# A change to a kernel

A Trainium2 kernel in Tile. Each change is traced through the code before it is run; then its result is given, and at the end why.

## The inputs

From the reference program:

~~~python
D_MODEL = 1024
BATCH = 1
SEQ = 512
DEPTH = 2
DEC_BATCH = 1
DEC_SEQ = 256
PAST_LEN = 128
N_MIXERS = 2
N_ATTN_LAYERS = (DEPTH + 1) // 2
N_FNET_LAYERS = DEPTH // 2
DA_HEADS = 8
DA_HEAD_DIM = D_MODEL // DA_HEADS // 2
ROPE_THETA = 10000.0
Q_BLOCK = 128
FNET_GROUPS = 4
FNET_GROUP_DIM = D_MODEL // FNET_GROUPS
MEM_TOKENS = 256
XA_HEADS = 4
XA_HEAD_DIM = D_MODEL // XA_HEADS
D_FF = 2816
CONV_WIDTH = 3
NORM_EPS = 1e-6
SUBLN_EPS = 1e-5
kernel_name = "hybrid_diffattn_fnet_encoder"
_drawn_inputs = setup_inputs
def setup_inputs(seed: int = 0) -> dict:
    key = jax.random.key(seed)
    ks = jax.random.split(key, 28)
    D, F = D_MODEL, D_FF
    def w(k, shape, fan_in):
        return jax.random.normal(k, shape, jnp.float32) * (fan_in ** -0.5)
    def gain(k, shape):
        return 1.0 + 0.05 * jax.random.normal(k, shape, jnp.float32)
    return {
        "x_prompt": jax.random.normal(ks[0], (BATCH, SEQ, D), jnp.float32),
        "x_sample": jax.random.normal(ks[1], (DEC_BATCH, DEC_SEQ, D), jnp.float32),
        "mem_prompt": jax.random.normal(ks[2], (BATCH, MEM_TOKENS, D), jnp.float32),
        "mem_sample": jax.random.normal(ks[3], (DEC_BATCH, MEM_TOKENS, D), jnp.float32),
        "norm_mix_g": gain(ks[4], (DEPTH, D)),
        "norm_xattn_g": gain(ks[5], (DEPTH, D)),
        "norm_mem_g": gain(ks[6], (DEPTH, D)),
        "norm_ffn_g": gain(ks[7], (DEPTH, D)),
        "final_norm_g": gain(ks[8], (D,)),
        "attn_w_qkv": w(ks[9], (N_ATTN_LAYERS, D, 3 * D), D),
        "attn_lambda_q1": 0.1 * jax.random.normal(ks[10], (N_ATTN_LAYERS, DA_HEAD_DIM), jnp.float32),
        "attn_lambda_k1": 0.1 * jax.random.normal(ks[11], (N_ATTN_LAYERS, DA_HEAD_DIM), jnp.float32),
        "attn_lambda_q2": 0.1 * jax.random.normal(ks[12], (N_ATTN_LAYERS, DA_HEAD_DIM), jnp.float32),
        "attn_lambda_k2": 0.1 * jax.random.normal(ks[13], (N_ATTN_LAYERS, DA_HEAD_DIM), jnp.float32),
        "attn_subln_g": gain(ks[14], (N_ATTN_LAYERS, 2 * DA_HEAD_DIM)),
        "attn_w_o": w(ks[15], (N_ATTN_LAYERS, D, D), D),
        "fnet_w_in": w(ks[16], (N_FNET_LAYERS, D, D), D),
        "fnet_w_out": w(ks[17], (N_FNET_LAYERS, D, D), D),
        "xattn_w_q": w(ks[18], (DEPTH, D, D), D),
        "xattn_w_kv": w(ks[19], (DEPTH, D, 2 * D), D),
        "xattn_w_o": w(ks[20], (DEPTH, D, D), D),
        "ffn_w_up": w(ks[21], (DEPTH, D, 2 * F), D),
        "ffn_conv_w": w(ks[22], (DEPTH, CONV_WIDTH, F), CONV_WIDTH),
        "ffn_conv_b": 0.02 * jax.random.normal(ks[23], (DEPTH, F), jnp.float32),
        "ffn_w_down": w(ks[24], (DEPTH, F, D), F),
    }
def setup_inputs(seed=0):
    import zlib
    import numpy as np
    out = dict(_drawn_inputs(seed))
    spreads = {}
    factors = {'norm_xattn_g': 8.0, 'norm_mem_g': 6.307, 'attn_lambda_q1': 8.0, 'ffn_conv_b': 4.632}
    for name, (base, spread) in spreads.items():
        noise = np.random.default_rng([zlib.crc32(name.encode()), seed]).standard_normal(out[name].shape)
        drawn = base * np.exp(spread * noise) if base else spread * noise
        out[name] = __import__('jax').numpy.asarray(drawn.astype(out[name].dtype))
    for name, factor in factors.items():
        out[name] = (out[name] * factor).astype(out[name].dtype)
    return out
~~~

## The kernel

This version passes the check below. Parts that the changes do not touch are left out, as marked.

~~~python
import math
from contextlib import ExitStack, contextmanager
import concourse.bass as bass
import concourse.tile as tile
from concourse import mybir
from concourse.masks import make_identity
from concourse._compat import with_exitstack
F32 = mybir.dt.float32
F32R = mybir.dt.float32r
AF = mybir.ActivationFunctionType
ALU = mybir.AluOpType
AX = mybir.AxisListType
PSUM = bass.MemoryType.PSUM
P = 128
D = 1024
KC = D // P
SP_, SS_ = 512, 256
T = SP_ + SS_
M = 512
GROUPS = ((0, SP_), (SP_, SS_))
NTC = T // P
DFF = 2816
NFF = DFF // P
DA_HEADS = 8
XA_HEADS = 4
FG = 4
EPS = 1e-6
SUB_EPS = 1e-5
LAMBDA_INIT = 0.8 - 0.6 * math.exp(-0.3 * 0)
FF_BLOCKS = ((0, 6), (6, 12), (12, 17), (17, 22))
V_MIX, V_XAT, V_MEM, V_FFN = 0, 16, 32, 48
V_FIN = 64
V_SUB = 72
V_CW = 73
V_CB = V_CW + 2 * 3 * NFF
NVEC = V_CB + 2 * NFF
@with_exitstack
def trunk_kernel(ctx: ExitStack, tc: tile.TileContext, a: dict):
    nc = tc.nc
    f32 = lambda ap: ap.bitcast(F32)
    def move(out, in_):
        nc.sync.dma_start(out=f32(out), in_=f32(in_))
    cpool = ctx.enter_context(tc.tile_pool(name="cpool", bufs=1))
    wpool = ctx.enter_context(tc.tile_pool(name="wpool", bufs=1))
    pages = ctx.enter_context(tc.tile_pool(name="pages", bufs=1))
    small = ctx.enter_context(tc.tile_pool(name="small", bufs=1))
    ident = cpool.tile([P, P], F32, name="ident")
    make_identity(nc, ident)
    ones = cpool.tile([P, 1], F32, name="ones")
    nc.vector.memset(ones, 1.0)
    mhalf = cpool.tile([P, 4], F32, name="mhalf")
    nc.vector.memset(mhalf, -0.5)
    vec = cpool.tile([P, NVEC], F32, name="vec")
    nc.sync.dma_start(out=vec, in_=a["vec"])
    def col(c, n=1):
        return vec[:, c:c + n]
    def dram(name, shape):
        return tc.dram_tile(shape, F32, name=name)
    q_scr = dram("q_scr", [DA_HEADS, 2, 2, 64, T])
    k_scr = dram("k_scr", [DA_HEADS, 2, 2, 64, T])
    v_scr = dram("v_scr", [2, NTC, P, D])
    xk_scr = [dram(f"xk_scr{i}", [2, KC, P, M]) for i in range(2)]
    xv_scr = [dram(f"xv_scr{i}", [2, 4, P, D]) for i in range(2)]
    x_scr = {n: tc.dram_tile([KC, P, T], F32, name=f"x_scr{n}") for n in (1, 3, 4)}
    @contextmanager
    def banks(name, **counts):
        with tc.tile_pool(name=f"ps_{name}", bufs=1, space=PSUM, reuse_waits="tile") as pool:
            phase.append((pool, counts))
            yield
            phase.pop()
    phase = []
    def bank(tag, name):
        pool, counts = phase[-1]
        return pool.tile([P, 512], F32, tag=tag, name=name, bufs=counts[tag])
    def psg(name):
        return bank("g", name)
    def pss(name):
        return bank("s", name)
    def page(which, name):
        return pages.tile([P, T], F32R, tag=which, name=name, bufs=16)
    def load_w(src, k, n, name, pool_l=False):
        raw = wpool.tile([P, k, n], F32, tag="raw", name=f"r_{name}", bufs=2)
        nc.sync.dma_start(out=raw, in_=src)
        hi = wpool.tile([P, k, n], F32R, tag="whi", name=f"h_{name}", bufs=3)
        nc.scalar.copy(out=hi, in_=raw)
        lo = wpool.tile([P, k, n], F32R, tag="wlo", name=f"l_{name}", bufs=3)
        eng = nc.gpsimd if pool_l else nc.vector
        eng.tensor_tensor(out=lo, in0=raw, in1=f32(hi), op=ALU.subtract)
        return hi, lo
    def mm3(ps, w, x, first, last):
        (wh, wl), (xh, xl) = w, x
        nc.tensor.matmul(out=ps, lhsT=wh, rhs=xh, start=first, stop=False)
        nc.tensor.matmul(out=ps, lhsT=wh, rhs=xl, start=False, stop=False)
        nc.tensor.matmul(out=ps, lhsT=wl, rhs=xh, start=False, stop=last)
    def gemm(ps, w, acts, sl):
        n = len(acts)
        for kc in range(n):
            mm3(ps, (w[0][:, kc, :], w[1][:, kc, :]),
                (acts[kc][0][:, sl], acts[kc][1][:, sl]), kc == 0, kc == n - 1)
    def split(hi, lo, src):
        nc.scalar.copy(out=hi, in_=src)
        nc.vector.tensor_tensor(out=lo, in0=src, in1=f32(hi), op=ALU.subtract)
    def scaled_split(hi, lo, src, g):
        nc.scalar.activation(hi, src, AF.Copy, scale=g)
        nc.vector.scalar_tensor_tensor(out=lo, in0=src, scalar=g, in1=f32(hi),
                                       op0=ALU.mult, op1=ALU.subtract)
    class Stats:
        def __init__(self, name, width=T):
            self.name = name
            self.acc = small.tile([P, T], F32, tag="acc", name=f"acc_{name}", bufs=1)
            self.seen = set()
            self.rs = small.tile([P, NTC], F32, tag="rs", name=f"rs_{name}", bufs=3)
            self.n = 0
        def add(self, src, off, n):
            self.n += 1
            sl = slice(off, off + n)
            if off not in self.seen:
                self.seen.add(off)
                nc.scalar.activation(self.acc[:, sl], src, AF.Square)
                return
            sq = small.tile([P, 512], F32, tag="sq", name=f"sq_{self.name}{self.n}", bufs=2)
            nc.scalar.activation(sq[:, :n], src, AF.Square)
            nc.gpsimd.tensor_tensor(out=self.acc[:, sl], in0=self.acc[:, sl], in1=sq[:, :n],
                                    op=ALU.add)
        def finish(self, groups=GROUPS):
            for off, n in groups:
                j0, nj = off // P, n // P
                rstd(self.rs[:, j0:j0 + nj], self.acc, off, nj, D, EPS, f"{self.name}{off}")
            return self.rs
    def rstd(out, sq, off, nj, dim, eps, name):
        pt = pss(f"pt_{name}")
        for j in range(nj):
            nc.tensor.matmul(out=pt[:, j:j + 1], lhsT=sq[:, off + j * P:off + (j + 1) * P],
                             rhs=ones, start=True, stop=True)
        ms = small.tile([P, 4], F32, tag="ms", name=f"ms_{name}", bufs=4)
        nc.vector.tensor_scalar(out=ms[:, :nj], in0=pt[:, :nj], scalar1=1.0 / dim, scalar2=eps,
                                op0=ALU.mult, op1=ALU.add)
        nc.gpsimd.tensor_tensor(out=out, in0=ms[:, :nj], in1=mhalf[:, :nj], op=ALU.pow)
    def bcast_rows(ps, rs, nj):
        for j in range(nj):
            nc.tensor.transpose(out=ps[:, j * P:(j + 1) * P],
                                in_=rs[:, j:j + 1].broadcast_to([P, P]), identity=ident)
    def bcast_all(rs, pool, name, groups=GROUPS, tag="rbc", bufs=1, width=T):
        rb = pool.tile([P, width], F32, tag=tag, name=name, bufs=bufs)
        for off, n in groups:
            pb = pss(f"pb_{name}{off}")
            bcast_rows(pb, rs[:, off // P:(off + n) // P], n // P)
            nc.scalar.copy(out=rb[:, off:off + n], in_=pb[:, :n])
        return rb
    def new_acts(which, name):
        return [(page(which, f"{name}h{c}"), page(which, f"{name}l{c}")) for c in range(KC)]
    def mem_prepare(pool, layer, rbc_m):
        acts = []
        for c in range(KC):
            t = pool.tile([P, M], F32, tag="m5", name=f"mt{layer}_{c}", bufs=3)
            nc.sync.dma_start(out=t, in_=a["memT"][:, c, :])
            nc.vector.scalar_tensor_tensor(out=t, in0=t, scalar=col(V_MEM + 8 * layer + c),
                                           in1=rbc_m, op0=ALU.mult, op1=ALU.mult)
            hi = pool.tile([P, M], F32R, tag="mnh", name=f"mnh{layer}_{c}", bufs=KC)
            lo = pool.tile([P, M], F32R, tag="mnl", name=f"mnl{layer}_{c}", bufs=KC)
            nc.scalar.copy(out=hi, in_=t)
            nc.gpsimd.tensor_tensor(out=lo, in0=t, in1=f32(hi), op=ALU.subtract)
            acts.append((hi, lo))
        return acts
    def spill(pool, tag, bufs, ps, dst_hi, dst_lo, name, scale=None):
        n = ps.shape[-1]
        hi = pool.tile([P, 512], F32, tag=tag, name=f"sph_{name}", bufs=bufs)[:, :n].bitcast(F32R)
        lo = pool.tile([P, 512], F32, tag=tag, name=f"spl_{name}", bufs=bufs)[:, :n].bitcast(F32R)
        if scale is None:
            split(hi, lo, ps)
        else:
            scaled_split(hi, lo, ps, scale)
        move(dst_hi, hi)
        move(dst_lo, lo)
    def mem_kv(pool, layer, acts):
        for n in range(KC):
            w = load_w(a["xk"][layer, n], KC, P, f"xk{layer}_{n}", True)
            ps = psg(f"xk{layer}_{n}")
            gemm(ps, w, acts, slice(0, M))
            spill(pool, "m5", 3, ps, xk_scr[layer][0, n], xk_scr[layer][1, n], f"k{layer}_{n}")
        for cb in range(4):
            w2 = [load_w(a["xv"][layer, cb, h], 4, 256, f"xv{layer}_{cb}{h}", True) for h in range(2)]
            for mc in range(4):
                ps = psg(f"xv{layer}_{cb}{mc}")
                token_major(ps[:, :256], acts, mc, w2)
                cs = slice(cb * 256, (cb + 1) * 256)
                spill(pool, "m5", 3, ps[:, :256], xv_scr[layer][0, mc, :, cs], xv_scr[layer][1, mc, :, cs],
                      f"v{layer}_{cb}{mc}")
    def token_major(ps, acts, tcn, w2):
        ts = slice(tcn * P, (tcn + 1) * P)
        for kc in range(KC):
            wh, wl = w2[kc // 4]
            xh, xl = acts[kc]
            nc.tensor.matmul(out=ps, lhsT=xh[:, ts], rhs=wh[:, kc % 4, :], start=kc == 0, stop=False)
            nc.tensor.matmul(out=ps, lhsT=xh[:, ts], rhs=wl[:, kc % 4, :], start=False, stop=False)
            nc.tensor.matmul(out=ps, lhsT=xl[:, ts], rhs=wh[:, kc % 4, :], start=False,
                             stop=kc == KC - 1)
    def residual(pool_x, wname, acts, x_src, x_dst, out_name, tag, bufs, each, w_src=None):
        tiles = []
        for n in range(KC):
            w = load_w(a[wname][n] if w_src is None else w_src(n), KC, P, f"{out_name}w{n}")
            xo = pool_x.tile([P, T], F32, tag="xo", name=f"{out_name}o{n}", bufs=2)
            nc.sync.dma_start(out=xo, in_=x_src[n] if not callable(x_src) else x_src(n))
            xn = pool_x.tile([P, T], F32, tag=tag, name=f"{out_name}x{n}", bufs=bufs)
            for off, ln in GROUPS:
                sl = slice(off, off + ln)
                ps = psg(f"{out_name}{n}_{off}")
                gemm(ps[:, :ln], w, acts, sl)
                nc.vector.tensor_tensor(out=xn[:, sl], in0=ps[:, :ln], in1=xo[:, sl], op=ALU.add)
                each(n, xn, off, ln)
            if x_dst is not None:
                nc.sync.dma_start(out=x_dst[n], in_=xn)
            tiles.append(xn)
        return tiles
    def feed(stats, acts, gcol):
        def each(n, xn, off, ln):
            sl = slice(off, off + ln)
            scaled_split(acts[n][0][:, sl], acts[n][1][:, sl], xn[:, sl], col(gcol + n))
            stats.add(xn[:, sl], off, ln)
        return each
    def cross_attention(layer, acts, rs, pq, po):
        with tc.tile_pool(name=f"xa{layer}", bufs=1, reuse_waits="tile") as pool:
            rs16 = pool.tile([P, NTC], F32, name=f"rs16_{layer}")
# ... lines 224 to 226 left out
            def query(n):
                w = load_w(a["xq"][layer, n], KC, P, f"xq{layer}_{n}")
                for off, ln in GROUPS:
                    sl = slice(off, off + ln)
                    ps = psg(f"xq{layer}_{n}_{off}")
                    gemm(ps[:, :ln], w, acts, sl)
                    split(q[n][0][:, sl], q[n][1][:, sl], ps[:, :ln])
            def load_head(h):
                kt, vt = [], []
                for i in range(2):
                    t = pool.tile([P, 2, M], F32R, tag=f"kt{i}", name=f"kt{layer}_{h}{i}", bufs=2)
                    move(t, xk_scr[layer][i, 2 * h:2 * h + 2].rearrange("c p m -> p c m"))
                    kt.append(t)
                    t = pool.tile([P, 4, 256], F32R, tag=f"vt{i}", name=f"vt{layer}_{h}{i}", bufs=2)
                    move(t, xv_scr[layer][i, :, :, h * 256:(h + 1) * 256].rearrange("c p e -> p c e"))
                    vt.append(t)
                return kt, vt
            def softmax(h, u, kt):
                nm = f"{layer}_{h}{u}"
                m0 = 0 if u < 2 else 256
                sc = bank("c", f"xs{nm}").rearrange("p (c m) -> p c m", c=2)
                for qc in range(2):
                    ts = slice((2 * u + qc) * P, (2 * u + qc + 1) * P)
                    for i in range(2):
                        qh, ql = q[2 * h + i]
                        kh, kl = kt[0][:, i, m0:m0 + 256], kt[1][:, i, m0:m0 + 256]
                        nc.tensor.matmul(out=sc[:, qc], lhsT=qh[:, ts], rhs=kh, start=i == 0, stop=False)
                        nc.tensor.matmul(out=sc[:, qc], lhsT=qh[:, ts], rhs=kl, start=False, stop=False)
                        nc.tensor.matmul(out=sc[:, qc], lhsT=ql[:, ts], rhs=kh, start=False, stop=i == 1)
                mx = pool.tile([P, 2], F32, tag="mx", name=f"mx{nm}", bufs=3)
                nc.vector.reduce_max(out=mx, in_=sc, axis=AX.X)
                nc.vector.scalar_tensor_tensor(out=mx, in0=mx, scalar=-1.0, in1=rs16[:, 2 * u:2 * u + 2],
                                               op0=ALU.mult, op1=ALU.mult)
                p = pool.tile([P, 2, 256], F32, tag="p", name=f"p{nm}", bufs=3)
                sm = pool.tile([P, 2], F32, tag="sm", name=f"sm{nm}", bufs=3)
                for qc in range(2):
                    nc.scalar.activation(p[:, qc], sc[:, qc], AF.Exp, bias=mx[:, qc:qc + 1],
                                         scale=rs16[:, 2 * u + qc:2 * u + qc + 1],
                                         accum_out=sm[:, qc:qc + 1])
                nc.vector.reciprocal(out=sm, in_=sm)
                for qc in range(2):
                    nc.vector.tensor_scalar(out=p[:, qc], in0=p[:, qc], scalar1=sm[:, qc:qc + 1],
                                            scalar2=None, op0=ALU.mult)
                return p
            def values(h, u, p, vt):
                nm = f"{layer}_{h}{u}"
                tp = pss(f"xt{nm}").rearrange("p (c m) -> p c m", c=2)
                for mc in range(2):
                    for qc in range(2):
                        nc.tensor.transpose(out=tp[:, mc, qc * P:(qc + 1) * P],
                                            in_=p[:, qc, mc * P:(mc + 1) * P], identity=ident)
                ph = pool.tile([P, 2, 256], F32R, tag="ph", name=f"ph{nm}", bufs=2)
                pl = pool.tile([P, 2, 256], F32R, tag="pl", name=f"pl{nm}", bufs=2)
                split(ph, pl, tp)
                av = pss(f"xav{nm}").rearrange("p (c m) -> p c m", c=2)
                for ec in range(2):
                    es = slice(ec * P, (ec + 1) * P)
                    for mc in range(2):
                        vc = mc if u < 2 else 2 + mc
                        mm3(av[:, ec], (vt[0][:, vc, es], vt[1][:, vc, es]), (ph[:, mc], pl[:, mc]),
                            mc == 0, mc == 1)
                for ec in range(2):
                    us = slice(u * 256, (u + 1) * 256)
                    split(o[2 * h + ec][0][:, us], o[2 * h + ec][1][:, us], av[:, ec])
# ... lines 291 to 303 left out
    def ffn(layer, pool, acts, rs, xr, ph_page, each_last):
        rbc = bcast_all(rs, pool, f"rbcf{layer}")
        hs_buf = []
        for i in range(2):
            hb = pool.tile([P, T + 3], F32, name=f"hs{layer}{i}")
# ... lines 309 to 311 left out
        for b, (j0, j1) in enumerate(FF_BLOCKS):
            hid = []
            for j in range(j0, j1):
# ... lines 315 to 326 left out
                c1 = pool.tile([P, W1], F32, tag="c1", name=f"c1_{nm}", bufs=2)
                nc.scalar.activation(c1, hs[:, 1:1 + W1], AF.Identity, scale=cw(1),
                                     bias=col(V_CB + layer * NFF + j))
                c2 = pool.tile([P, W1], F32, tag="c2", name=f"c2_{nm}", bufs=1)
                nc.vector.scalar_tensor_tensor(out=c2, in0=hs[:, 0:W1], scalar=cw(0), in1=c1,
                                               op0=ALU.mult, op1=ALU.add)
                c3 = pool.tile([P, W1], F32, tag="c1", name=f"c3_{nm}", bufs=2)
                nc.vector.scalar_tensor_tensor(out=c3, in0=hs[:, 2:2 + W1], scalar=cw(2), in1=c2,
                                               op0=ALU.mult, op1=ALU.add)
                ge = pool.tile([P, W1], F32, tag="ge", name=f"ge_{nm}", bufs=2)
                nc.scalar.activation(ge, c3, AF.Gelu_apprx_tanh)
                h = pool.tile([P, T], F32, tag="h", name=f"h_{nm}", bufs=1)
                gr = pool.tile([P, T], F32, tag="gr", name=f"gr_{nm}", bufs=1)
# ... lines 340 to 362 left out
    nlam = cpool.tile([P, 1], F32, name="nlam")
    gsub = cpool.tile([P, 1], F32, name="gsub")
    nc.vector.tensor_scalar(out=gsub, in0=col(V_SUB), scalar1=1.0 - LAMBDA_INIT, scalar2=None, op0=ALU.mult)
    acts_a = new_acts("pa", "xa")
    with banks("a1", g=4, s=4), tc.tile_pool(name="a1", bufs=1, reuse_waits="tile") as pool:
        st = Stats("x0")
        each = feed(st, acts_a, V_MIX)
        for c in range(KC):
            xc = pool.tile([P, T], F32, tag="xc", name=f"xc{c}", bufs=2)
            nc.sync.dma_start(out=xc, in_=a["xT"][:, c, :])
            for off, ln in GROUPS:
                each(c, xc, off, ln)
        lamv = pool.tile([P, 4, 64], F32, name="lamv")
        nc.sync.dma_start(out=lamv, in_=a["lam"].broadcast_to([P, 4, 64]))
        lprod = pool.tile([P, 2, 64], F32, name="lprod")
        lsum = pool.tile([P, 2], F32, name="lsum")
# ... lines 379 to 383 left out
        cs = pool.tile([P, 2, SP_], F32, name="cs")
        nc.sync.dma_start(out=cs, in_=a["rope"])
        rs0 = st.finish()
        rs8 = cpool.tile([P, NTC], F32, name="rs8")
        nc.vector.tensor_scalar(out=rs8, in0=rs0, scalar1=1.0 / 8.0, scalar2=None, op0=ALU.mult)
        rbc0 = bcast_all(rs0, pool, "rbc0")
        csk = pool.tile([P, 2, T], F32, name="csk")
        for i in range(2):
            for off, ln in GROUPS:
                nc.vector.tensor_tensor(out=csk[:, i, off:off + ln], in0=cs[:, i, :ln],
                                        in1=rbc0[:, off:off + ln], op=ALU.mult)
        for hp in range(4):
            for isk in range(2):
                nm = f"{'k' if isk else 'q'}{hp}"
                wa = load_w(a["qk"][hp, isk, 0], KC, P, f"{nm}a")
                wb = load_w(a["qk"][hp, isk, 1], KC, P, f"{nm}b")
                outs = [[pool.tile([P, T], F32R, tag="rot", name=f"rot{nm}{i}{j}", bufs=4) for j in range(2)]
                        for i in range(2)]
                for off, ln in GROUPS:
                    sl = slice(off, off + ln)
                    pa, pb = psg(f"pa{nm}{off}"), psg(f"pb{nm}{off}")
                    gemm(pa[:, :ln], wa, acts_a, sl)
                    gemm(pb[:, :ln], wb, acts_a, sl)
                    cc, ss = (csk[:, 0, sl], csk[:, 1, sl]) if isk else (cs[:, 0, :ln], cs[:, 1, :ln])
                    for i, (u, v, op) in enumerate(((pa, pb, ALU.subtract), (pb, pa, ALU.add))):
                        t1 = pool.tile([P, 512], F32, tag="t1", name=f"t1{nm}{off}{i}", bufs=2)
                        t2 = pool.tile([P, 512], F32, tag="t2", name=f"t2{nm}{off}{i}", bufs=2)
                        nc.vector.tensor_tensor(out=t1[:, :ln], in0=u[:, :ln], in1=cc, op=ALU.mult)
                        nc.vector.tensor_tensor(out=t2[:, :ln], in0=v[:, :ln], in1=ss, op=ALU.mult)
                        nc.vector.tensor_tensor(out=t1[:, :ln], in0=t1[:, :ln], in1=t2[:, :ln], op=op)
                        split(outs[i][0][:, sl], outs[i][1][:, sl], t1[:, :ln])
                scr = k_scr if isk else q_scr
                for i in range(2):
                    for j in range(2):
                        for hh in range(2):
                            move(scr[2 * hp + hh, j, i], outs[i][j][64 * hh:64 * hh + 64, :])
        for cb in range(4):
            w2 = [load_w(a["v"][cb, h], 4, 256, f"v{cb}{h}") for h in range(2)]
            for tcn in range(NTC):
                ps = psg(f"v{cb}{tcn}")
                token_major(ps[:, :256], acts_a, tcn, w2)
                sl = slice(cb * 256, (cb + 1) * 256)
                spill(pool, "sp", 4, ps[:, :256], v_scr[0, tcn, :, sl], v_scr[1, tcn, :, sl], f"v{cb}{tcn}",
                      scale=rs0[:, tcn:tcn + 1])
    o_a = new_acts("pa", "oa")
    a2_banks = ctx.enter_context(ExitStack())
    a2_banks.enter_context(banks("a2", g=2, c=4, s=2))
    with (tc.tile_pool(name="a2", bufs=1, reuse_waits="tile") as pool,
          tc.tile_pool(name="mpool", bufs=1, reuse_waits="tile") as mpool):
        stm = Stats("mem")
        for c in range(KC):
            raw = mpool.tile([P, M], F32, tag="m5", name=f"mst{c}", bufs=3)
            nc.sync.dma_start(out=raw, in_=a["memT"][:, c, :])
            stm.add(raw, 0, M)
        rsm = stm.finish(((0, M),))
        rbm = bcast_all(rsm, mpool, "rbm", ((0, M),), width=M)
        macts = mem_prepare(mpool, 0, rbm)
        def load_head(h):
            kst, qh_, ql_, vh = [], [], [], []
            for c in range(2):
                t = page("pb", f"kst{h}{c}")
                move(t, k_scr[h].rearrange("j i (r c) t -> c (j i r) t", c=2)[c])
                kst.append(t)
                for j, lst in ((0, qh_), (1, ql_)):
                    t = page("pb", f"qst{h}{c}{j}")
                    for r in range(2):
                        move(t[64 * r:64 * r + 64, :],
                             q_scr[h, j].rearrange("i (r c) t -> c (i r) t", c=2)[c])
                    lst.append(t)
            for j in range(2):
                t = page("pb", f"vh{h}{j}").rearrange("p (c e) -> p c e", c=NTC)
                move(t, v_scr[j, :, :, h * P:(h + 1) * P].rearrange("c p e -> p c e"))
                vh.append(t)
            return kst, qh_, ql_, vh
        def softmax(h, u, qc, kst, qh_, ql_):
            k0, nk = (0, SP_) if u < 2 else (SP_, SS_)
            tq = 2 * u + qc
            nm = f"{h}_{tq}"
            ts = slice(tq * P, (tq + 1) * P)
            p = pool.tile([P, 2, 512], F32, tag="p", name=f"p{nm}", bufs=3)
            mx = pool.tile([P, 2], F32, tag="mx", name=f"mx{nm}", bufs=3)
            sm = pool.tile([P, 2], F32, tag="sm", name=f"sm{nm}", bufs=3)
            scs = []
            for c in range(2):
                sc = bank("c", f"sc{nm}{c}")
                ks = kst[c][:, k0:k0 + nk]
                nc.tensor.matmul(out=sc[:, :nk], lhsT=qh_[c][:, ts], rhs=ks, start=True, stop=False)
                nc.tensor.matmul(out=sc[:, :nk], lhsT=ql_[c][:, ts], rhs=ks, start=False, stop=True)
                nc.vector.reduce_max(out=mx[:, c:c + 1], in_=sc[:, :nk], axis=AX.X)
                scs.append(sc)
            nc.vector.tensor_scalar(out=mx, in0=mx, scalar1=rs8[:, tq:tq + 1], scalar2=-1.0,
                                    op0=ALU.mult, op1=ALU.mult)
            for c in range(2):
                nc.scalar.activation(p[:, c, :nk], scs[c][:, :nk], AF.Exp, bias=mx[:, c:c + 1],
                                     scale=rs8[:, tq:tq + 1], accum_out=sm[:, c:c + 1])
            nc.vector.reciprocal(out=sm, in_=sm)
            nc.vector.tensor_scalar(out=p[:, 1, :nk], in0=p[:, 1, :nk], scalar1=sm[:, 1:2],
                                    scalar2=nlam[:, 0:1], op0=ALU.mult, op1=ALU.mult)
            nc.vector.scalar_tensor_tensor(out=p[:, 0, :nk], in0=p[:, 0, :nk], scalar=sm[:, 0:1],
                                           in1=p[:, 1, :nk], op0=ALU.mult, op1=ALU.add)
            return p
        def transposed(h, u, qc, p, aT):
            nkc = (SP_ if u < 2 else SS_) // P
            tp = pss(f"tp{h}{u}{qc}")
            for kc in range(nkc):
                nc.tensor.transpose(out=tp[:, kc * P:(kc + 1) * P], in_=p[:, 0, kc * P:(kc + 1) * P],
                                    identity=ident)
            qs = slice(qc * P, (qc + 1) * P)
            split(aT[0][:, :nkc, qs], aT[1][:, :nkc, qs],
                  tp[:, :nkc * P].rearrange("p (c q) -> p c q", q=P))
        def values(h, u, aT, vh):
            k0, nkc = (0, SP_ // P) if u < 2 else (SP_ // P, SS_ // P)
            av = pss(f"av{h}{u}")[:, :256]
            for kc in range(nkc):
                mm3(av, (vh[0][:, k0 + kc, :], vh[1][:, k0 + kc, :]), (aT[0][:, kc], aT[1][:, kc]),
                    kc == 0, kc == nkc - 1)
            osb = pool.tile([P, 256], F32, tag="osb", name=f"osb{h}{u}", bufs=2)
            nc.scalar.copy(out=osb, in_=av)
            osq = small.tile([P, 512], F32, tag="sq", name=f"osq{h}{u}", bufs=2)[:, :256]
            nc.scalar.activation(osq, osb, AF.Square)
            return osb, osq
        def sub_norm(h, u, osb, osq):
            ro = pool.tile([P, 2], F32, tag="ro", name=f"ro{h}{u}", bufs=2)
            rstd(ro, osq, 0, 2, P, SUB_EPS, f"o{h}{u}")
            pb = pss(f"rob{h}{u}")
            bcast_rows(pb, ro, 2)
            us = slice(u * 256, (u + 1) * 256)
            nc.vector.scalar_tensor_tensor(out=osb, in0=osb, scalar=gsub[:, 0:1], in1=pb[:, :256],
                                           op0=ALU.mult, op1=ALU.mult)
            split(o_a[h][0][:, us], o_a[h][1][:, us], osb)
        tiles = [(h, u, qc) for h in range(DA_HEADS) for u in range(3) for qc in range(2)]
        heads, ps_, aTs, ovs = {}, {}, {}, {}
        for i in range(len(tiles) + 4):
            if i < len(tiles):
                h, u, qc = tiles[i]
                if h not in heads:
                    heads[h] = load_head(h)
                ps_[i] = softmax(h, u, qc, *heads[h][:3])
            if 1 <= i <= len(tiles):
                h, u, qc = tiles[i - 1]
                if not qc:
                    aTs[h, u] = [pool.tile([P, 4, 256], F32R, tag=f"aT{j}", name=f"aT{h}{u}{j}", bufs=2)
                                 for j in range(2)]
                transposed(h, u, qc, ps_.pop(i - 1), aTs[h, u])
                if qc:
                    ovs[h, u] = values(h, u, aTs.pop((h, u)), heads[h][3])
            if i >= 3 and tiles[min(i - 3, len(tiles) - 1)][2] and i - 3 < len(tiles):
                h, u, _ = tiles[i - 3]
                sub_norm(h, u, *ovs.pop((h, u)))
        mem_kv(mpool, 0, macts)
        mem_kv(mpool, 1, mem_prepare(mpool, 1, rbm))
    st = Stats("x1")
    acts = new_acts("pb", "x1")
    with tc.tile_pool(name="wo_a", bufs=1, reuse_waits="tile") as pool:
        residual(pool, "o", o_a, lambda n: a["xT"][:, n, :], x_scr[1], "oa_", "xn", 2, feed(st, acts, V_XAT))
    rs = st.finish()
    a2_banks.close()
    def attend_and_feed(layer, acts, rs, x_in, p_in, p_alt, make_last):
        with banks(f"xa{layer}", g=4, c=2, s=2):
            o = cross_attention(layer, acts, rs, p_alt, p_in)
            pool = ffn_pools[layer].enter_context(tc.tile_pool(name=f"ffn{layer}", bufs=1, reuse_waits="tile"))
            st = Stats(f"f{layer}")
            acts2 = new_acts(p_alt, f"xf{layer}")
            xr = residual(pool, None, o, x_in, None, f"ob{layer}_", "xr", KC, feed(st, acts2, V_FFN + 8 * layer),
                          w_src=lambda n: a["xo"][layer, n])
            rs = st.finish()
        with ffn_pools[layer], banks(f"ffn{layer}", g=4, s=4):
            each, done = make_last(pool, xr)
            ffn(layer, pool, acts2, rs, xr, p_in, each)
            return done()
    ffn_pools = [ExitStack(), ExitStack()]
    def into_mixer(pool, xr):
        st = Stats("x3")
        acts = new_acts("pa", "x3")
        f = feed(st, acts, V_MIX + 8)
        def each(n, xn, off, ln):
            f(n, xn, off, ln)
            if off:
                nc.sync.dma_start(out=x_scr[3][n], in_=xn)
        return each, lambda: (acts, st.finish())
    acts3, rs3 = attend_and_feed(0, acts, rs, x_scr[1], "pb", "pa", into_mixer)
    f = []
    with banks("fnet", g=4, s=4):
        with tc.tile_pool(name="fnet", bufs=1, reuse_waits="tile") as pool:
            def table(src, shape, name):
                raw_shape = [P] + shape
                hi = pool.tile(raw_shape, F32R, name=f"{name}h")
                lo = pool.tile(raw_shape, F32R, name=f"{name}l")
                for c in range(shape[0]):
                    raw = wpool.tile([P, shape[1]], F32, tag="raw", name=f"{name}r{c}", bufs=2)
                    nc.sync.dma_start(out=raw, in_=src[:, c, :])
                    nc.scalar.copy(out=hi[:, c], in_=raw)
                    nc.vector.tensor_tensor(out=lo[:, c], in0=raw, in1=f32(hi[:, c]), op=ALU.subtract)
                return hi, lo
            NH = 258
# ... lines 579 to 581 left out
            ny = [pool.tile([P, NTC, P], F32R, name=f"ny{j}") for j in range(2)]
            for t in ny:
                nc.gpsimd.memset(f32(t), 0.0)
            nyq = [pool.tile([P, T], F32R, name=f"nyq{j}") for j in range(2)]
            for g in range(FG):
# ... lines 587 to 597 left out
                abh = pool.tile([P, NTC, 256], F32R, tag="abh", name=f"abh{g}", bufs=1)
                abl = pool.tile([P, NTC, 256], F32R, tag="abl", name=f"abl{g}", bufs=1)
# ... lines 600 to 612 left out
                for (off, ln), tabs in zip(GROUPS, seq):
                    sl = slice(off, off + ln)
                    nt = ln // P
                    if ln == SP_:
# ... lines 617 to 624 left out
                        ev = pool.tile([P, NH], F32, tag="ev", name=f"ev{g}", bufs=1)
                        nc.scalar.copy(out=ev, in_=eo[0][:, :NH])
                        src = pool.tile([P, SP_], F32, tag="ft", name=f"ft{g}", bufs=1)
# ... lines 628 to 648 left out
            for (off, ln), tabs in zip(GROUPS, seq):
# ... lines 650 to 656 left out
                if ln == SP_:
                    src = pool.tile([P, SP_], F32, tag="ft", name="nyt", bufs=1)
# ... lines 659 to 668 left out
        with tc.tile_pool(name="wo_d", bufs=1, reuse_waits="tile") as pool:
            residual(pool, "fout", f, x_scr[3], x_scr[4], "fo_", "xn", 2, feed(st4, acts4, V_XAT + 8))
        rs4 = st4.finish()
    def into_output(pool, xr):
        st = Stats("fin")
        def each(n, xn, off, ln):
            st.add(xn[:, off:off + ln], off, ln)
            if n < KC - 1:
                return
            st.finish(((off, ln),))
            pb = pss(f"pbfin{off}")
            bcast_rows(pb, st.rs[:, off // P:(off + ln) // P], ln // P)
            for c in range(KC):
                y = pool.tile([P, 512], F32, tag="y", name=f"y{c}{off}", bufs=2)
                nc.vector.scalar_tensor_tensor(out=y[:, :ln], in0=xr[c][:, off:off + ln], scalar=col(V_FIN + c),
                                               in1=pb[:, :ln], op0=ALU.mult, op1=ALU.mult)
                nc.sync.dma_start(out=a["yT"][:, c, off:off + ln], in_=y[:, :ln])
        return each, lambda: None
    attend_and_feed(1, acts4, rs4, x_scr[4], "pa", "pb", into_output)
def _stationary(np, w):
    k, n = w.shape
    return np.ascontiguousarray(w.reshape(k // P, P, n // P, P).transpose(2, 1, 0, 3))
def _moving(np, w):
    k, n = w.shape
    return np.ascontiguousarray(w.reshape(2, 4, P, n // 256, 256).transpose(3, 0, 2, 1, 4))
def _chunks(np, v):
    return np.ascontiguousarray(v.reshape(-1, P).T)
def _constants(np):
# ... lines 697 to 700 left out
    rope = np.stack([np.tile(np.repeat(t.T, 2, 0), (2, 1)) for t in (np.cos(ang), np.sin(ang))], axis=1)
# ... lines 702 to 711 left out
        scale = 1.0 / np.sqrt(s * 256.0)
# ... lines 713 to 726 left out
    qk = wqkv[:, :2 * D].reshape(D, 2, 4, 2, 2, 2, 32).transpose(0, 2, 1, 5, 3, 6, 4)
# ... lines 728 to 743 left out
def kernel(**inputs):
# ... lines 745 to 749 left out
    for name, v in _layout(np, inputs).items():
        arrays[f"in_{name}"] = v
        args[name] = nc.dram_tensor(f"in_{name}", v.shape, mybir.dt.from_np(v.dtype), kind="ExternalInput").ap()
    args["yT"] = nc.dram_tensor("out_yT", (P, KC, T), F32, kind="ExternalOutput").ap()
# ... lines 754 to 759 left out
~~~

## The check

Each version is built for the chip and then run in the instruction-level simulator with its race detector on. The run must end, and the outputs must be finite and agree with the reference within bounds. A version can fail by a data race, a semaphore race, a deadlock, NaN or inf, wrong values, a read of memory that it has not written, or a refusal by the build. The simulator fills memory that was never written with NaN and refuses most reads of bytes that still belong to an earlier tile. Tile gives a tile its slot at its first write; tiles of one tag take their slots in the order in which the code first writes them, while other ready work may be reordered; a deadlock over slots is found when the kernel is built.

## Change 1, to the kernel above

~~~diff
--- before.py
+++ after.py
@@ -58,6 +58,7 @@
         return tc.dram_tile(shape, F32, name=name)
     q_scr = dram("q_scr", [DA_HEADS, 2, 2, 64, T])
     k_scr = dram("k_scr", [DA_HEADS, 2, 2, 64, T])
+    o_scr = dram("o_scr", [DA_HEADS // 2, 2, P, T])
     v_scr = dram("v_scr", [2, NTC, P, D])
     xk_scr = [dram(f"xk_scr{i}", [2, KC, P, M]) for i in range(2)]
     xv_scr = [dram(f"xv_scr{i}", [2, 4, P, D]) for i in range(2)]
@@ -133,8 +134,12 @@
             nc.tensor.matmul(out=pt[:, j:j + 1], lhsT=sq[:, off + j * P:off + (j + 1) * P],
                              rhs=ones, start=True, stop=True)
         ms = small.tile([P, 4], F32, tag="ms", name=f"ms_{name}", bufs=4)
-        nc.vector.tensor_scalar(out=ms[:, :nj], in0=pt[:, :nj], scalar1=1.0 / dim, scalar2=eps,
-                                op0=ALU.mult, op1=ALU.add)
+        if isinstance(eps, float):
+            nc.vector.tensor_scalar(out=ms[:, :nj], in0=pt[:, :nj], scalar1=1.0 / dim, scalar2=eps,
+                                    op0=ALU.mult, op1=ALU.add)
+        else:
+            nc.vector.scalar_tensor_tensor(out=ms[:, :nj], in0=pt[:, :nj], scalar=1.0 / dim, in1=eps,
+                                           op0=ALU.mult, op1=ALU.add)
         nc.gpsimd.tensor_tensor(out=out, in0=ms[:, :nj], in1=mhalf[:, :nj], op=ALU.pow)
     def bcast_rows(ps, rs, nj):
         for j in range(nj):
@@ -152,7 +157,7 @@
     def mem_prepare(pool, layer, rbc_m):
         acts = []
         for c in range(KC):
-            t = pool.tile([P, M], F32, tag="m5", name=f"mt{layer}_{c}", bufs=3)
+            t = pool.tile([P, M], F32, tag="m5", name=f"mt{layer}_{c}", bufs=2)
             nc.sync.dma_start(out=t, in_=a["memT"][:, c, :])
             nc.vector.scalar_tensor_tensor(out=t, in0=t, scalar=col(V_MEM + 8 * layer + c),
                                            in1=rbc_m, op0=ALU.mult, op1=ALU.mult)
@@ -177,14 +182,14 @@
             w = load_w(a["xk"][layer, n], KC, P, f"xk{layer}_{n}", True)
             ps = psg(f"xk{layer}_{n}")
             gemm(ps, w, acts, slice(0, M))
-            spill(pool, "m5", 3, ps, xk_scr[layer][0, n], xk_scr[layer][1, n], f"k{layer}_{n}")
+            spill(pool, "m5", 2, ps, xk_scr[layer][0, n], xk_scr[layer][1, n], f"k{layer}_{n}")
         for cb in range(4):
             w2 = [load_w(a["xv"][layer, cb, h], 4, 256, f"xv{layer}_{cb}{h}", True) for h in range(2)]
             for mc in range(4):
                 ps = psg(f"xv{layer}_{cb}{mc}")
                 token_major(ps[:, :256], acts, mc, w2)
                 cs = slice(cb * 256, (cb + 1) * 256)
-                spill(pool, "m5", 3, ps[:, :256], xv_scr[layer][0, mc, :, cs], xv_scr[layer][1, mc, :, cs],
+                spill(pool, "m5", 2, ps[:, :256], xv_scr[layer][0, mc, :, cs], xv_scr[layer][1, mc, :, cs],
                       f"v{layer}_{cb}{mc}")
     def token_major(ps, acts, tcn, w2):
         ts = slice(tcn * P, (tcn + 1) * P)
@@ -364,17 +369,20 @@
     gsub = cpool.tile([P, 1], F32, name="gsub")
     nc.vector.tensor_scalar(out=gsub, in0=col(V_SUB), scalar1=1.0 - LAMBDA_INIT, scalar2=None, op0=ALU.mult)
     acts_a = new_acts("pa", "xa")
-    with banks("a1", g=4, s=4), tc.tile_pool(name="a1", bufs=1, reuse_waits="tile") as pool:
+    a_banks, a1 = ExitStack(), ExitStack()
+    a_banks.enter_context(banks("a", g=3, c=3, s=2))
+    with tc.tile_pool(name="a2", bufs=1, reuse_waits="tile") as pool2:
+        pool = a1.enter_context(tc.tile_pool(name="a1", bufs=1, reuse_waits="tile"))
         st = Stats("x0")
         each = feed(st, acts_a, V_MIX)
         for c in range(KC):
-            xc = pool.tile([P, T], F32, tag="xc", name=f"xc{c}", bufs=2)
+            xc = f32(pool.tile([P, T], F32R, tag="rot", name=f"xc{c}", bufs=4))
             nc.sync.dma_start(out=xc, in_=a["xT"][:, c, :])
             for off, ln in GROUPS:
                 each(c, xc, off, ln)
-        lamv = pool.tile([P, 4, 64], F32, name="lamv")
+        lamv = pool.tile([P, 512], F32, tag="t1", name="lamv", bufs=2)[:, :256].rearrange("p (k d) -> p k d", k=4)
         nc.sync.dma_start(out=lamv, in_=a["lam"].broadcast_to([P, 4, 64]))
-        lprod = pool.tile([P, 2, 64], F32, name="lprod")
+        lprod = pool.tile([P, 512], F32, tag="t2", name="lprod", bufs=2)[:, :128].rearrange("p (k d) -> p k d", k=2)
         lsum = pool.tile([P, 2], F32, name="lsum")
         nc.vector.tensor_tensor(out=lprod, in0=lamv[:, 0:2], in1=lamv[:, 2:4], op=ALU.mult)
         nc.vector.reduce_sum(out=lsum, in_=lprod, axis=AX.X)
@@ -386,58 +394,58 @@
         rs0 = st.finish()
         rs8 = cpool.tile([P, NTC], F32, name="rs8")
         nc.vector.tensor_scalar(out=rs8, in0=rs0, scalar1=1.0 / 8.0, scalar2=None, op0=ALU.mult)
-        rbc0 = bcast_all(rs0, pool, "rbc0")
+        rbc0 = bcast_all(rs0, pool, "rbc0", tag="rot", bufs=4)
         csk = pool.tile([P, 2, T], F32, name="csk")
         for i in range(2):
             for off, ln in GROUPS:
                 nc.vector.tensor_tensor(out=csk[:, i, off:off + ln], in0=cs[:, i, :ln],
                                         in1=rbc0[:, off:off + ln], op=ALU.mult)
-        for hp in range(4):
-            for isk in range(2):
-                nm = f"{'k' if isk else 'q'}{hp}"
-                wa = load_w(a["qk"][hp, isk, 0], KC, P, f"{nm}a")
-                wb = load_w(a["qk"][hp, isk, 1], KC, P, f"{nm}b")
-                outs = [[pool.tile([P, T], F32R, tag="rot", name=f"rot{nm}{i}{j}", bufs=4) for j in range(2)]
-                        for i in range(2)]
-                for off, ln in GROUPS:
-                    sl = slice(off, off + ln)
-                    pa, pb = psg(f"pa{nm}{off}"), psg(f"pb{nm}{off}")
-                    gemm(pa[:, :ln], wa, acts_a, sl)
-                    gemm(pb[:, :ln], wb, acts_a, sl)
-                    cc, ss = (csk[:, 0, sl], csk[:, 1, sl]) if isk else (cs[:, 0, :ln], cs[:, 1, :ln])
-                    for i, (u, v, op) in enumerate(((pa, pb, ALU.subtract), (pb, pa, ALU.add))):
-                        t1 = pool.tile([P, 512], F32, tag="t1", name=f"t1{nm}{off}{i}", bufs=2)
-                        t2 = pool.tile([P, 512], F32, tag="t2", name=f"t2{nm}{off}{i}", bufs=2)
-                        nc.vector.tensor_tensor(out=t1[:, :ln], in0=u[:, :ln], in1=cc, op=ALU.mult)
-                        nc.vector.tensor_tensor(out=t2[:, :ln], in0=v[:, :ln], in1=ss, op=ALU.mult)
-                        nc.vector.tensor_tensor(out=t1[:, :ln], in0=t1[:, :ln], in1=t2[:, :ln], op=op)
-                        split(outs[i][0][:, sl], outs[i][1][:, sl], t1[:, :ln])
-                scr = k_scr if isk else q_scr
-                for i in range(2):
-                    for j in range(2):
-                        for hh in range(2):
-                            move(scr[2 * hp + hh, j, i], outs[i][j][64 * hh:64 * hh + 64, :])
-        for cb in range(4):
+        def project(hp, isk):
+            nm = f"{'k' if isk else 'q'}{hp}"
+            wa = load_w(a["qk"][hp, isk, 0], KC, P, f"{nm}a")
+            wb = load_w(a["qk"][hp, isk, 1], KC, P, f"{nm}b")
+            outs = [[pool.tile([P, T], F32R, tag="rot", name=f"rot{nm}{i}{j}", bufs=4) for j in range(2)]
+                    for i in range(2)]
+            for off, ln in GROUPS:
+                sl = slice(off, off + ln)
+                pa, pb = psg(f"pa{nm}{off}"), psg(f"pb{nm}{off}")
+                gemm(pa[:, :ln], wa, acts_a, sl)
+                gemm(pb[:, :ln], wb, acts_a, sl)
+                cc, ss = (csk[:, 0, sl], csk[:, 1, sl]) if isk else (cs[:, 0, :ln], cs[:, 1, :ln])
+                for i, (u, v, op) in enumerate(((pa, pb, ALU.subtract), (pb, pa, ALU.add))):
+                    t1 = pool.tile([P, 512], F32, tag="t1", name=f"t1{nm}{off}{i}", bufs=2)
+                    t2 = pool.tile([P, 512], F32, tag="t2", name=f"t2{nm}{off}{i}", bufs=2)
+                    nc.vector.tensor_tensor(out=t1[:, :ln], in0=u[:, :ln], in1=cc, op=ALU.mult)
+                    nc.vector.tensor_tensor(out=t2[:, :ln], in0=v[:, :ln], in1=ss, op=ALU.mult)
+                    nc.vector.tensor_tensor(out=t1[:, :ln], in0=t1[:, :ln], in1=t2[:, :ln], op=op)
+                    split(outs[i][0][:, sl], outs[i][1][:, sl], t1[:, :ln])
+            scr = k_scr if isk else q_scr
+            for i in range(2):
+                for j in range(2):
+                    for hh in range(2):
+                        move(scr[2 * hp + hh, j, i], outs[i][j][64 * hh:64 * hh + 64, :])
+        def project_v(cb):
             w2 = [load_w(a["v"][cb, h], 4, 256, f"v{cb}{h}") for h in range(2)]
             for tcn in range(NTC):
                 ps = psg(f"v{cb}{tcn}")
                 token_major(ps[:, :256], acts_a, tcn, w2)
                 sl = slice(cb * 256, (cb + 1) * 256)
-                spill(pool, "sp", 4, ps[:, :256], v_scr[0, tcn, :, sl], v_scr[1, tcn, :, sl], f"v{cb}{tcn}",
+                spill(pool, "sp", 3, ps[:, :256], v_scr[0, tcn, :, sl], v_scr[1, tcn, :, sl], f"v{cb}{tcn}",
                       scale=rs0[:, tcn:tcn + 1])
-    o_a = new_acts("pa", "oa")
-    a2_banks = ctx.enter_context(ExitStack())
-    a2_banks.enter_context(banks("a2", g=2, c=4, s=2))
-    with (tc.tile_pool(name="a2", bufs=1, reuse_waits="tile") as pool,
-          tc.tile_pool(name="mpool", bufs=1, reuse_waits="tile") as mpool):
+        project(0, 0)
+        project(0, 1)
+        project_v(0)
+        project(1, 0)
+        project(1, 1)
+        for cb in range(1, 4):
+            project_v(cb)
         stm = Stats("mem")
         for c in range(KC):
-            raw = mpool.tile([P, M], F32, tag="m5", name=f"mst{c}", bufs=3)
+            raw = pool.tile([P, M], F32, tag="sp", name=f"mst{c}", bufs=3)
             nc.sync.dma_start(out=raw, in_=a["memT"][:, c, :])
             stm.add(raw, 0, M)
         rsm = stm.finish(((0, M),))
-        rbm = bcast_all(rsm, mpool, "rbm", ((0, M),), width=M)
-        macts = mem_prepare(mpool, 0, rbm)
+        o_a = []
         def load_head(h):
             kst, qh_, ql_, vh = [], [], [], []
             for c in range(2):
@@ -455,14 +463,14 @@
                 move(t, v_scr[j, :, :, h * P:(h + 1) * P].rearrange("c p e -> p c e"))
                 vh.append(t)
             return kst, qh_, ql_, vh
-        def softmax(h, u, qc, kst, qh_, ql_):
+        def softmax(h, u, qc, sm, kst, qh_, ql_):
             k0, nk = (0, SP_) if u < 2 else (SP_, SS_)
             tq = 2 * u + qc
             nm = f"{h}_{tq}"
             ts = slice(tq * P, (tq + 1) * P)
-            p = pool.tile([P, 2, 512], F32, tag="p", name=f"p{nm}", bufs=3)
-            mx = pool.tile([P, 2], F32, tag="mx", name=f"mx{nm}", bufs=3)
-            sm = pool.tile([P, 2], F32, tag="sm", name=f"sm{nm}", bufs=3)
+            p = pool2.tile([P, 2, 512], F32, tag="p", name=f"p{nm}", bufs=3)
+            mx = pool2.tile([P, 2], F32, tag="mx", name=f"mx{nm}", bufs=3)
+            rt = pool2.tile([P, 1], F32, tag="rt", name=f"rt{nm}", bufs=3)
             scs = []
             for c in range(2):
                 sc = bank("c", f"sc{nm}{c}")
@@ -475,12 +483,12 @@
                                     op0=ALU.mult, op1=ALU.mult)
             for c in range(2):
                 nc.scalar.activation(p[:, c, :nk], scs[c][:, :nk], AF.Exp, bias=mx[:, c:c + 1],
-                                     scale=rs8[:, tq:tq + 1], accum_out=sm[:, c:c + 1])
-            nc.vector.reciprocal(out=sm, in_=sm)
-            nc.vector.tensor_scalar(out=p[:, 1, :nk], in0=p[:, 1, :nk], scalar1=sm[:, 1:2],
-                                    scalar2=nlam[:, 0:1], op0=ALU.mult, op1=ALU.mult)
-            nc.vector.scalar_tensor_tensor(out=p[:, 0, :nk], in0=p[:, 0, :nk], scalar=sm[:, 0:1],
-                                           in1=p[:, 1, :nk], op0=ALU.mult, op1=ALU.add)
+                                     scale=rs8[:, tq:tq + 1], accum_out=sm[:, c, qc:qc + 1])
+            nc.vector.reciprocal(out=rt, in_=sm[:, 1, qc:qc + 1])
+            nc.vector.tensor_scalar(out=rt, in0=rt, scalar1=sm[:, 0, qc:qc + 1], scalar2=nlam[:, 0:1],
+                                    op0=ALU.mult, op1=ALU.mult)
+            nc.vector.scalar_tensor_tensor(out=p[:, 0, :nk], in0=p[:, 1, :nk], scalar=rt[:, 0:1],
+                                           in1=p[:, 0, :nk], op0=ALU.mult, op1=ALU.add)
             return p
         def transposed(h, u, qc, p, aT):
             nkc = (SP_ if u < 2 else SS_) // P
@@ -497,47 +505,70 @@
             for kc in range(nkc):
                 mm3(av, (vh[0][:, k0 + kc, :], vh[1][:, k0 + kc, :]), (aT[0][:, kc], aT[1][:, kc]),
                     kc == 0, kc == nkc - 1)
-            osb = pool.tile([P, 256], F32, tag="osb", name=f"osb{h}{u}", bufs=2)
+            osb = pool2.tile([P, 256], F32, tag="osb", name=f"osb{h}{u}", bufs=2)
             nc.scalar.copy(out=osb, in_=av)
             osq = small.tile([P, 512], F32, tag="sq", name=f"osq{h}{u}", bufs=2)[:, :256]
             nc.scalar.activation(osq, osb, AF.Square)
             return osb, osq
-        def sub_norm(h, u, osb, osq):
-            ro = pool.tile([P, 2], F32, tag="ro", name=f"ro{h}{u}", bufs=2)
-            rstd(ro, osq, 0, 2, P, SUB_EPS, f"o{h}{u}")
+        def sub_norm(h, u, sm, osb, osq):
+            ro = pool2.tile([P, 2], F32, tag="ro", name=f"ro{h}{u}", bufs=2)
+            e = pool2.tile([P, 2], F32, tag="e", name=f"e{h}{u}", bufs=2)
+            nc.vector.scalar_tensor_tensor(out=e, in0=sm[:, 0], scalar=SUB_EPS, in1=sm[:, 0],
+                                           op0=ALU.mult, op1=ALU.mult)
+            rstd(ro, osq, 0, 2, P, e, f"o{h}{u}")
             pb = pss(f"rob{h}{u}")
             bcast_rows(pb, ro, 2)
             us = slice(u * 256, (u + 1) * 256)
             nc.vector.scalar_tensor_tensor(out=osb, in0=osb, scalar=gsub[:, 0:1], in1=pb[:, :256],
                                            op0=ALU.mult, op1=ALU.mult)
-            split(o_a[h][0][:, us], o_a[h][1][:, us], osb)
+            if h >= DA_HEADS // 2:
+                split(o_a[h][0][:, us], o_a[h][1][:, us], osb)
+                return
+            parts = [pool2.tile([P, 256], F32R, tag="ot", name=f"ot{h}{u}{j}", bufs=4) for j in range(2)]
+            split(*parts, osb)
+            for j in range(2):
+                move(o_scr[h, j][:, us], parts[j])
         tiles = [(h, u, qc) for h in range(DA_HEADS) for u in range(3) for qc in range(2)]
-        heads, ps_, aTs, ovs = {}, {}, {}, {}
-        for i in range(len(tiles) + 4):
+        heads, ps_, aTs, ovs, sums = {}, {}, {}, {}, {}
+        for i in range(len(tiles) + 3):
             if i < len(tiles):
                 h, u, qc = tiles[i]
                 if h not in heads:
+                    if h in (2, 4):
+                        project(h // 2 + 1, 0)
+                        project(h // 2 + 1, 1)
+                    if h == 4:
+                        a1.close()
+                        o_a.extend(new_acts("pa", "oa"))
                     heads[h] = load_head(h)
-                ps_[i] = softmax(h, u, qc, *heads[h][:3])
+                if not qc:
+                    sums[h, u] = pool2.tile([P, 2, 2], F32, tag="sm", name=f"sm{h}{u}", bufs=4)
+                ps_[i] = softmax(h, u, qc, sums[h, u], *heads[h][:3])
             if 1 <= i <= len(tiles):
                 h, u, qc = tiles[i - 1]
                 if not qc:
-                    aTs[h, u] = [pool.tile([P, 4, 256], F32R, tag=f"aT{j}", name=f"aT{h}{u}{j}", bufs=2)
+                    aTs[h, u] = [pool2.tile([P, 4, 256], F32R, tag=f"aT{j}", name=f"aT{h}{u}{j}", bufs=2)
                                  for j in range(2)]
                 transposed(h, u, qc, ps_.pop(i - 1), aTs[h, u])
                 if qc:
                     ovs[h, u] = values(h, u, aTs.pop((h, u)), heads[h][3])
-            if i >= 3 and tiles[min(i - 3, len(tiles) - 1)][2] and i - 3 < len(tiles):
+            if 3 <= i and tiles[i - 3][2]:
                 h, u, _ = tiles[i - 3]
-                sub_norm(h, u, *ovs.pop((h, u)))
-        mem_kv(mpool, 0, macts)
-        mem_kv(mpool, 1, mem_prepare(mpool, 1, rbm))
+                sub_norm(h, u, sums.pop((h, u)), *ovs.pop((h, u)))
+        for h in range(DA_HEADS // 2):
+            for j in range(2):
+                move(o_a[h][j], o_scr[h, j])
+        with tc.tile_pool(name="mpool", bufs=1, reuse_waits="tile") as mpool:
+            for layer in range(2):
+                rbm = pss(f"rbm{layer}")
+                bcast_rows(rbm, rsm, M // P)
+                mem_kv(mpool, layer, mem_prepare(mpool, layer, rbm))
     st = Stats("x1")
     acts = new_acts("pb", "x1")
     with tc.tile_pool(name="wo_a", bufs=1, reuse_waits="tile") as pool:
         residual(pool, "o", o_a, lambda n: a["xT"][:, n, :], x_scr[1], "oa_", "xn", 2, feed(st, acts, V_XAT))
     rs = st.finish()
-    a2_banks.close()
+    a_banks.close()
     def attend_and_feed(layer, acts, rs, x_in, p_in, p_alt, make_last):
         with banks(f"xa{layer}", g=4, c=2, s=2):
             o = cross_attention(layer, acts, rs, p_alt, p_in)
~~~

### Trace

1. The diff, hunk by hunk.
 - New DRAM tile `o_scr` [4, 2, 128, 768].
 - `rstd` gets a branch for an `eps` that is a tile.
 - Tag "m5" drops from 3 to 2 buffers in `mem_prepare` and `mem_kv`.
 - Phases a1 and a2 share one PSUM pool with g=3, c=3, s=2. Pool "a2" (`pool2`) is opened outside "a1", and a1 is closed by hand.
 - `xc` and `rbc0` move to tag "rot"; `lamv` and `lprod` move to "t1" and "t2".
 - Projections become `project` and `project_v`, and "sp" has 3 buffers.
 - Memory statistics use "sp". `o_a` is created late.
 - Softmax leaves its row sums to `sub_norm`. Heads 0–3 are spilled to `o_scr` and reloaded.
 - `mpool` opens after attention, and `rbm` lives in PSUM.

2. Does deferred normalisation change the values? The old result is p0/S0 + nlam·p1/S1. The new `rt` is `S0·nlam/S1`, and `p[:, 0]` becomes p1·rt + p0, which is S0 times the old result. In `sub_norm`, `e` is SUB_EPS·S0², so the mean square plus `e` is S0² times the old quantity. The power −0.5 supplies 1/S0, which cancels the factor. Layout: `osq` is the matmul's stationary operand, so `pt` column j holds the tokens of block j on partitions. `sm[:, 0]` is [P, 2], with the same tokens on partitions and `qc` as the column. The two match. Since the maximum is subtracted, each sum is at least about 1 and at most about 512, so nothing overflows.

3. Operand legality. In `rstd`, `in0=pt` is PSUM, and `in1=eps` is SBUF [P, 2] with nj=2. The Trainium skill's PSUM page allows a VectorE instruction only one PSUM tensor input, and there is one. In `mem_prepare`, `in1=rbc_m` is PSUM [P, 512] and `in0=t` is SBUF, again one. Its GpSimd subtraction reads only `t` and `hi`, both SBUF. The `rt` instruction has two fp32 [P, 1] scalars, so they share a dtype. EPS and SUB_EPS are Python floats, so other callers of `rstd` take the old branch.

4. Sum-tile lifetime. `sums[h, u]` for pair k is made at i=2k and last read at i=2k+4, after pair k+2 has begun. Three are live, and "sm" has 4. Pair 0: softmax at i=0 and 1, values at i=2, `sub_norm` at i=4. A middle pair, k=12 (h=4, u=0): 24, 25, 26, 28. The last, k=23: tiles 46 and 47, values at i=48, `sub_norm` at i=50. The loop runs to 48+3−1=50, so `tiles[i - 3]` reaches 47 and stays in range. `osb` and `osq` each have two live, k and k+1, in two buffers.

5. Is every head projected before `load_head` reads it? `project(0, ·)` and `project(1, ·)` write heads 0–3, and all four `project_v` calls precede the loop. At h=2, `h // 2 + 1` is 2, giving heads 4 and 5. At h=4 it is 3, giving heads 6 and 7. The first loads of heads 4 and 6 follow those writes in the code, and Tile tracks the DRAM tiles.

6. Could `acts_a` be overwritten by `o_a`, both in "pa" with 16 slots? `o_a.extend(new_acts("pa", "oa"))` comes after `project(3, 1)`, the last reader of `acts_a`. First writes of `o_a[4]` come at i=28. Head 3's last `sub_norm` is at i=26 and takes the `o_scr` path. After the loop, `move(o_a[h][j], o_scr[h, j])` writes pages 0–3 in full: three slices `us` of 256 make 768 columns. Slots follow write order, and the 16 released pages cover the 16 new ones. The spilled bits are the rounded hi and lo parts, and DMA copies them unchanged.

7. PSUM slots. 3+3+2=8 banks. `softmax` holds two "c" banks until the exponentials; the next tile's first takes the third, and its second waits for one to be freed. `project` needs `pa` and `pb` together, and g=3 gives both. "s": `tp` is freed by its split, `av` by `osb` and `pt` by `ms`, none of which needs a later "s" bank. `rbm` holds one bank through `mem_prepare`, whose writers need only SBUF slots. `mem_kv` takes "g". No cycle appears.

8. SBUF slots. "sp" with 3 buffers and "m5" with 2 each hold a hi/lo pair; the moves free it without needing a third. The eight "rot" `xc` tiles rotate through four slots, then `rbc0`, then four outputs per projection. `lamv` uses 256 of 512 columns (4×64), `lprod` 128 (2×64). "rs" has 3: `rs0`, `rsm`, then x1. `rsm` columns 0–3 are written by `finish(((0, M),))`, exactly those read by `bcast_rows(rbm, rsm, 4)`.

9. Does a1 beside a2 fit? Bytes per partition, small tiles padded to 32:
 - Pages 32×3072=98304; wpool 8×4096=32768; small 3072+96+4096+128=7392; cpool 512+32+32+1024+32+32+32=1696. Base 140160.
 - a2: p 12288, aT 16384, osb 2048, ot 4096, mx 96, rt 96, sm 128, ro 64, e 64, together 35264.
 - a1: rot 12288, t1 4096, t2 4096, cs 4096, csk 6144, sp 6144, lsum 32, together 36896.
 - Sum 212320, against about 208 KiB. The SBUF page calls that usable size approximate.

 The old a2 plus mpool stood at 140160+30976+40960=212096, which built, so growth is 224 bytes. The new `mpool` is 4096+16384+16384=36864, under a1's 36896. An unseen tile in the left-out lambda lines could matter, but the printed sum fits.

10. Pool closing and names. `pool2` opens first, a1 second; a1 closes at h=4 before `mpool` opens, so nesting is last in, first out. No a1 tile is requested after `a1.close()`: softmax, values and `sub_norm` use `pool2`. `project` reads `pool` and `cs` from the outer scope, and neither is rebound before its last call; `mem_kv`'s `cs` is local. `a_banks` closes after `st.finish()` of x1, so "s" and "g" exist for the residual.

11. Weighing. No fault was found in values, slots, legality or order. The riskiest new access is the reload of `o_a[0..3]` from `o_scr`; it is closed by the tracked `move(o_scr[h, j][:, us], parts[j])` for all three u before it. The remaining doubt is the space margin of about 500 bytes. The forecast is a pass.

Verdict before the run: it passes the check (chance of passing: 87 in 100).

### Result

The version passed the check.

## Why change 1 passed

A near version produced NaN or inf:

~~~text
NonfiniteError: o_scr_82 has 65536 nan elements, 66.66666666666666%
~~~

From that version to this one:

~~~diff
--- before.py
+++ after.py
@@ -541,7 +541,4 @@
                         a1.close()
                         o_a.extend(new_acts("pa", "oa"))
-                        for hh in range(4):
-                            for j in range(2):
-                                move(o_a[hh][j], o_scr[hh, j])
                     heads[h] = load_head(h)
                 if not qc:
@@ -559,4 +556,7 @@
                 h, u, _ = tiles[i - 3]
                 sub_norm(h, u, sums.pop((h, u)), *ovs.pop((h, u)))
+        for h in range(DA_HEADS // 2):
+            for j in range(2):
+                move(o_a[h][j], o_scr[h, j])
         with tc.tile_pool(name="mpool", bufs=1, reuse_waits="tile") as mpool:
             for layer in range(2):
~~~

The place that could most easily break is the reload of heads 0–3 from `o_scr`. A read depends only on writes that come earlier in the code, so every `move(o_scr[h, j][:, us], parts[j])` must be written before `move(o_a[h][j], o_scr[h, j])`.

`sub_norm` for pair k = 3h+u runs at i = 2k+4, near the end of the loop body. Head 3's three pairs (k = 9, 10, 11) run at i = 22, 24 and 26. The passing code reloads after the loop, whose last trip is i = 50, so all three slices exist.

The near version reloaded inside `if h == 4`, at i = 24, before that trip's own `sub_norm`. Only u=0 of head 3 was then written; u=1 and u=2 were not. That is 512 of 768 columns, and 128 × 512 = 65536 elements, which is 66.67 % of 128 × 768. The message gives exactly that count and share for `o_scr_82`. Heads 0–2 had finished by i = 20.

The rule that the simulator fills unwritten memory with NaN comes from the check's statement; the order comes from the code.

On a chip. No chip run of this version is shown, and a pass in the simulator leaves that open.

The trace in hindsight. The forecast was right. Step 6 decided it: it puts "Head 3's last `sub_norm`" at i=26 and the reload after the loop, with three slices of 256 filling 768 columns; step 11 names the same access as the riskiest.

Recounted: 140160+35264+36896 = 212320 bytes, the earlier 212096, growth 224, margin about 500; the `sums` lifetimes and the loop's end at 50 also hold.

Step 9 left open whether the left-out lambda lines hold a tile. The pass settles that the build found room and that no slot cycle stopped it.

To carry over. When a software-pipelined loop spills results and later reloads them, compute the iteration of the last delayed write and check that the reload stands after it in the code; the loop variable reaching the next head does not mean the previous head is finished.
